# A change to a kernel

A Trainium2 kernel in raw Bass. Each change is traced through the code before it is run; then its result is given, and at the end why.

## The inputs

From the reference program:

~~~python
D_MODEL = 1024
BATCH = 1
SEQ = 256
DEPTH = 1
SSM_EXPAND = 2
D_INNER = SSM_EXPAND * D_MODEL
SSM_HEAD_DIM = 64
SSM_HEADS = D_INNER // SSM_HEAD_DIM
SSM_GROUPS = 4
SSM_STATE = 128
SSM_CONV = 4
SSM_CHUNK = 128
D_CONV = D_INNER + 2 * SSM_GROUPS * SSM_STATE
ATT_HEADS = 16
ATT_HEAD_DIM = 64
ATT_KV_GROUPS = 4
ATT_HPG = ATT_HEADS // ATT_KV_GROUPS
ATT_WIDTH = ATT_HEADS * ATT_HEAD_DIM
KV_WIDTH = ATT_KV_GROUPS * ATT_HEAD_DIM
CMP_BLOCK = 32
CMP_STRIDE = 16
CMP_HIDDEN = 256
SLC_BLOCK = 64
SLC_TOPK = 16
WINDOW = 512
ATT_Q_BLOCK = 64
FORCE_BONUS = 1000.0
N_BRANCH = 2
EPS = 1e-6
NEG_INF = -1e30
IN_SIZES = (D_INNER, D_CONV, SSM_HEADS, ATT_WIDTH, 6 * KV_WIDTH, 3 * ATT_HEADS, ATT_WIDTH, N_BRANCH * D_MODEL)
IN_SPLITS = tuple(int(v) for v in np.cumsum(IN_SIZES)[:-1])
IN_TOTAL = int(sum(IN_SIZES))
kernel_name = 'hybrid_ssd_nsa_griffin_block'
_drawn_inputs = setup_inputs
def setup_inputs(seed: int = 0) -> dict:
    key = jax.random.key(seed)
    ks = jax.random.split(key, 24)
    nl = DEPTH
    def nrm(k, shape, sd):
        return jax.random.normal(k, shape, jnp.float32) * sd
    dt0 = jnp.exp(jax.random.uniform(ks[9], (nl, SSM_HEADS), jnp.float32, math.log(1e-3), math.log(1e-1)))
    fan_cmp = CMP_BLOCK * ATT_HEAD_DIM
    return {
        'x': nrm(ks[0], (BATCH, SEQ, D_MODEL), 1.0),
        'c': nrm(ks[1], (BATCH, D_MODEL), 1.0),
        'w_ada': nrm(ks[2], (nl, D_MODEL, 3 * D_MODEL), 0.5 * D_MODEL ** -0.5),
        'b_ada': nrm(ks[3], (nl, 3 * D_MODEL), 0.01),
        'g_pre': 1.0 + nrm(ks[4], (nl, D_MODEL), 0.05),
        'g_post': 1.0 + nrm(ks[5], (nl, D_MODEL), 0.05),
        'w_in': nrm(ks[6], (nl, D_MODEL, IN_TOTAL), D_MODEL ** -0.5),
        'conv_w': nrm(ks[7], (nl, SSM_CONV, D_CONV), SSM_CONV ** -0.5),
        'conv_b': nrm(ks[8], (nl, D_CONV), 0.01),
        'dt_bias': dt0 + jnp.log(-jnp.expm1(-dt0)),
        'a_log': jnp.log(jax.random.uniform(ks[10], (nl, SSM_HEADS), jnp.float32, 1.0, 16.0)),
        'd_skip': 1.0 + nrm(ks[11], (nl, SSM_HEADS), 0.1),
        'g_ssm_norm': 1.0 + nrm(ks[12], (nl, D_INNER), 0.05),
        'w_ssm_out': nrm(ks[13], (nl, D_INNER, D_MODEL), D_INNER ** -0.5),
        'cmp_pos_k': nrm(ks[14], (nl, CMP_BLOCK, ATT_HEAD_DIM), 0.1),
        'cmp_w1_k': nrm(ks[15], (nl, fan_cmp, CMP_HIDDEN), fan_cmp ** -0.5),
        'cmp_w2_k': nrm(ks[16], (nl, CMP_HIDDEN, ATT_HEAD_DIM), CMP_HIDDEN ** -0.5),
        'cmp_pos_v': nrm(ks[17], (nl, CMP_BLOCK, ATT_HEAD_DIM), 0.1),
        'cmp_w1_v': nrm(ks[18], (nl, fan_cmp, CMP_HIDDEN), fan_cmp ** -0.5),
        'cmp_w2_v': nrm(ks[19], (nl, CMP_HIDDEN, ATT_HEAD_DIM), CMP_HIDDEN ** -0.5),
        'w_nsa_out': nrm(ks[20], (nl, ATT_WIDTH, D_MODEL), ATT_WIDTH ** -0.5),
        'w_out': nrm(ks[21], (nl, D_MODEL, D_MODEL), D_MODEL ** -0.5),
    }
def setup_inputs(seed=0):
    import zlib
    import numpy as np
    out = dict(_drawn_inputs(seed))
    spreads = {}
    factors = {'b_ada': 4.38,
     'conv_b': 8.0,
     'd_skip': 2.923,
     'g_ssm_norm': 2.891,
     'cmp_pos_k': 64.0,
     'cmp_pos_v': 6.157,
     'cmp_w1_k': 5.192,
     'cmp_w2_k': 5.071}
    for name, (base, spread) in spreads.items():
        noise = np.random.default_rng([zlib.crc32(name.encode()), seed]).standard_normal(out[name].shape)
        drawn = base * np.exp(spread * noise) if base else spread * noise
        out[name] = jnp.asarray(drawn.astype(out[name].dtype))
    for name, factor in factors.items():
        out[name] = (out[name] * factor).astype(out[name].dtype)
    return out
~~~

## The kernel

This version passes the check below. Parts that the changes do not touch are left out, as marked.

~~~python
import math
import numpy as np
import concourse.bass as bass
from concourse import mybir
P = 128
SEQ, D_MODEL = 256, 1024
D_INNER, SSM_HEADS, HEAD_DIM, SSM_GROUPS, STATE, CHUNK = 2048, 32, 64, 4, 128, 128
ATT_HEADS, KV_GROUPS, HPG = 16, 4, 4
CMP_BLOCK, CMP_STRIDE, CMP_HIDDEN = 32, 16, 256
N_CMP = (SEQ - CMP_BLOCK) // CMP_STRIDE + 1
EPS = 1e-6
NEG = -1e30
KT = D_MODEL // P
# ... lines 14 to 16 left out
TPG = 4
# ... lines 18 to 29 left out
def weight_units():
    units = [("dtg", 0, 0)]
    units += [("b", j, 0) for j in range(4)] + [("c", j, 0) for j in range(4)]
    for g in range(SSM_GROUPS):
        units += [("x", TPG * g + j, 0) for j in range(TPG)] + [("z", TPG * g + j, 0) for j in range(TPG)]
    units += [("kc", j, 0) for j in range(2)] + [("vc", j, 0) for j in range(2)]
# ... lines 36 to 50 stand in the diff
        after.setdefault(u, []).extend(steps)
    put(2, ("dtT", 0))
    put(6, ("acs", 0))
# ... lines 54 to 56 left out
    for g in range(SSM_GROUPS):
# ... lines 58 to 61 left out
        put(b + 3, ("st", g))
        put(b + 4, ("y", 4 * g), ("y", 4 * g + 1), ("seg", 2 * g + 1))
        put(b + 5, ("ea", 2 * g + 1))
# ... lines 65 to 73 stand in the diff
    put(54, ("hidT", 1))
    put(55, ("kcp", 0))
# ... lines 76 to 114 stand in the diff
    HAPPENS[_s] = _seen.get(_s[0], 0)
    _seen[_s[0]] = HAPPENS[_s] + 1
    if _s[0] in T_STEPS:
        for _n in range(2 if _s[0] == "pt" else 1):
            T_IDX[_s + (_n,)] = len(T_IDX)
    if _s[0] in ("seg", "sc"):
        S_IDX[_s] = len(S_IDX)
    if _s[0] in ("y", "pv"):
        Y_IDX[_s] = len(Y_IDX)
TH_IDX, _pending = {}, None
for _kind, _j, _part in UNITS:
    if _part != LAST_PART.get(_kind, 0):
        continue
    if _kind in CONV or _pending:
# ... lines 129 to 131 left out
    if _kind in CONV:
        _pending = (_kind, _j)
    elif _kind in ("z", "za", "w1k", "w1v"):
        TH_IDX[(_kind, _j)] = len(TH_IDX)
# ... lines 136 to 139 left out
for _name, _n in (("c", KT), ("conv_w", 96), ("conv_b", 24), ("dt_bias", 1), ("g_pre", 8), ("g_post", 8), ("b_ada", 24),
                  ("g_ssm", 16), ("d_skip", 16), ("a_log", SSM_HEADS), ("pos_k", 32), ("pos_v", 32),
                  ("w2k", 256), ("w2v", 128)):
    _par(_name, _n)
CST = {}
# ... lines 145 to 155 stand in the diff
    def place(name, shape, dt, at=None):
        size = (int(np.prod(shape[1:])) * (2 if dt == bf16 else 4) + 63) // 64 * 64
        off = cursor[0] if at is None else at
        if at is None:
            cursor[0] += size
        return nc.alloc_sbuf_tensor_at(name, shape, dt, offset=off)
# ... lines 162 to 164 left out
    RAW = place("w_raw", [P, RAW_SLOTS, 1024], f32)
# ... lines 166 to 168 left out
    CS = place("consts", [P, CST["end"][1]], f32)
    IDB = place("ident_bf16", [P, P], bf16)
    MSL = place("mask_sl_bf16", [P, P], bf16)
    MQK = place("mask_qk_bf16", [P, P], bf16)
# ... lines 173 to 178 stand in the diff
    F0 = place("dt_gate_T", [P, SEQ], f32)
# ... lines 180 to 197 left out
    q_at = cursor[0]
# ... lines 199 to 202 left out
    over_at = cursor[0]
    kb = 1024
    assert over_at + 48 * kb <= 229344, over_at
    ADA = place("w_ada_shift_scale", [P, KT, 2048], f32, at=z_at)
    XT = place("x_T", [P, KT, SEQ], f32, at=over_at)
# ... lines 208 to 243 left out
    ALQ = place("alibi_q", [P, ATT_HEADS * SEQ], bf16, at=over_at + 36 * kb)
    ALK = place("alibi_k", [P, 2, SEQ], bf16, at=over_at + 47 * kb)
# ... lines 246 to 248 left out
    MH = place("merged_hi", [P, 8, SEQ], f32r, at=z_at)
# ... lines 250 to 260 stand in the diff
        return PR[:, a + lo:(b if hi is None else a + hi)]
    def cst(name, lo=0, hi=None):
        a, b = CST[name]
# ... lines 264 to 267 left out
    YB = [nc.alloc_psum_tensor(f"y{i}", [P, 512], f32) for i in range(2)]
    sems = {}
    def sem(name):
        if name not in sems:
            sems[name] = nc.alloc_semaphore(name)
# ... lines 273 to 280 stand in the diff
        for n in ("g_free", "t_full", "t_free", "s_full", "s_free", "y_full", "y_free"))
    consts_made, zeros = sem("consts_made"), sem("zeros")
    cw_ready, sqx_done, ssx_full, varx_done, rx_done, ada_full, rows_done, modT_full, h_f32, h_hi, h_ready = map(
        sem, ("cw_ready", "sqx", "ssx_full", "varx", "rx", "ada_full", "rows", "modT_full", "h_f32", "h_hi_done", "h_ready"))
    abs_done, dt_exp, dt_u, dt_ln, a_exp, gate_tanh, adt_done, hi4_done, cols_ready = map(
        sem, ("abs", "dt_exp", "dt_u", "dt_ln", "a_exp", "gate_tanh", "adt", "hi4", "cols_ready"))
    conv_acc, th_full, gated = map(sem, ("conv_acc_s", "th_full", "gated"))
    xds_done, mv_done, ce_done, ypre_done, ysq_done, rn_done, ynf_done, ynh_done, yn_done = map(
        sem, ("xds", "mv", "ce", "ypre", "ysq", "rn", "ynf", "ynh", "yn"))
    mm_done = [sem("mm0"), sem("mm1")]
# ... lines 291 to 298 stand in the diff
    def conv_src(kind, j):
# ... lines 300 to 302 left out
    def wait_small_full(eng, key):
        eng.wait_ge(t_full[T_IDX[key] % 2], T_IDX[key] // 2 + 1)
    def wait_small_out(eng, key):
        eng.wait_ge(t_free[T_IDX[key] % 2], T_IDX[key] // 2 + 1)
# ... lines 307 to 322 left out
    def wait_y_full(eng, key):
        eng.wait_ge(y_full[Y_IDX[key] % 2], Y_IDX[key] // 2 + 1)
    def wait_y_out(eng, key):
        eng.wait_ge(y_free[Y_IDX[key] % 2], Y_IDX[key] // 2 + 1)
    def finished_tile(u):
        kind, j, part = UNITS[u]
        return (kind, j) if part == LAST_PART.get(kind, 0) else None
    def compress_blocks(eng, e, b):
# ... lines 331 to 333 left out
        for g in range(KV_GROUPS):
            rows = slice(64 * (g % 2), 64 * (g % 2) + 64)
            kv = KVC[rows, 2 * b + g // 2, :].rearrange("p (j r n) -> p n r j", r=8, n=2)
            for n in range(2):
                for half in range(2):
                    r = PR[rows, pos + 16 * half + n:pos + 16 * half + 16:2].unsqueeze(2).to_broadcast([64, 8, N_CMP])
                    e.tensor_tensor(BLK[64 * n:64 * n + 64, b, 8 * half:8 * half + 8, N_CMP * g:N_CMP * (g + 1)],
                                    kv[:, n, :, half:half + N_CMP], r, ALU.add).then_inc(blk_done[b], 1)
                    if b:
                        eng.wait_ge(blk_done[b], 4 * g + 2 * n + half + 1)
# ... lines 344 to 356 stand in the diff
                        sp.wait_ge(lo_ready, SPLIT_IDX[v] + 1)
# ... lines 358 to 372 stand in the diff
                sp.dma_start(out[:, m, :], OUT[:, m, :]).then_inc(out_done, 16)
            sp.wait_ge(out_done, 8 * 16)
        @block.tensor
        def _(pe):
            ident = cst("ident")
            pe.wait_ge(cst_in_s, 16)
            pe.wait_ge(sqx_done, 1)
            for k in range(KT):
                last = nc.tensor.matmul(YB[0][:, 0:SEQ], cst("ones"), SQX[:, k, :], start=(k == 0), stop=(k == KT - 1))
            last.then_inc(ssx_full, 1)
            pe.wait_ge(par_in_s, 16)
# ... lines 384 to 390 left out
            pe.wait_ge(zeros, 1)
# ... lines 392 to 398 stand in the diff
                    pe.wait_ge(t_free[n % 2], n // 2)
                return TB[n % 2]
            def end_small(ins, key):
                ins.then_inc(t_full[T_IDX[key] % 2], 1)
# ... lines 403 to 408 stand in the diff
                    wait_tile_out(pe, tiles[tile - 2])
                raw = RAW[:, u % RAW_SLOTS, :]
                if kind in NATIVE:
                    b = 0 if kind == "w1k" else 1
                    pe.wait_ge(w_in[u % RAW_SLOTS], 16 * (u // RAW_SLOTS + 1))
# ... lines 414 to 419 left out
                    last.then_inc(native_mm, 1)
                    return
                n = SPLIT_IDX[u]
                if kind == "ssm":
                    hi, lo, k0, parts = YNH, YNL, 8 * part, 2
                    if j == 0:
# ... lines 426 to 433 stand in the diff
                    hi, lo, k0, parts = HH, HL, 0, 1
# ... lines 435 to 440 stand in the diff
                    w_lo = WL[:, n % LO_SLOTS, P * k:P * k + P]
                    first, end = (k == 0 and part == 0), (k == KT - 1 and part == parts - 1)
# ... lines 443 to 446 left out
            for step in STEPS:
# ... lines 448 to 450 left out
                elif what == "dtT":
# ... lines 452 to 454 left out
                    for c in range(2):
                        last = nc.tensor.transpose(bank[:, P * c:P * c + P], F0[:, P * c:P * c + P], ident)
                    end_small(last, key)
                elif what == "acs":
# ... lines 459 to 464 stand in the diff
                    last = nc.tensor.matmul(bank[:, 256:256 + SSM_HEADS], cst("tri_strict"), ADT4[:, 0, 0, :],
                                            start=True, stop=True)
                    end_small(last, key)
                elif what == "bt":
                    key = step + (0,)
                    bank = begin_small(key)
                    pe.wait_ge(gated, TH_IDX[("b", 3)] + 1)
# ... lines 472 to 547 left out
                        last = nc.tensor.matmul(bank[:, 0:SEQ], cst("ones"), SQ[:, t, :], start=(t == 0), stop=(t == TPG - 1))
# ... lines 549 to 637 left out
                elif what == "pv":
                    n = Y_IDX[step]
                    bank = YB[n % 2]
                    if n >= 2:
# ... lines 642 to 647 stand in the diff
                        wait_small_out(pe, ("pt", h, 0))
                        wait_small_out(pe, ("pt", h, 1))
                    nc.tensor.matmul(bank[:, 0:SEQ], VC[:, g, i % 2, :], PCT[:, g, :], start=True, stop=False,
                                     skip_group_check=True)
                    for b in range(2):
                        for kt in range(2):
                            for k in range(2):
                                src = PT[:, k, b, 0:SEQ] if kt == 0 else PT[:, k, b, SEQ:SEQ + P]
# ... lines 656 to 675 stand in the diff
                elif what == "osq":
                    if i == 0:
                        wait_y_out(pe, ("pv", 6))
                        wait_y_out(pe, ("pv", 7))
                    wait_tile_out(pe, ("out", i))
                    last = nc.tensor.matmul(YB[0][:, 0:SEQ], cst("ones"), SQO[:, i % 2, :], start=(i == 0), stop=(i == 7))
                    last.then_inc(osq_full, 1)
        @block.scalar
        def _(act):
            def split_hi(n):
                u = SPLIT_UNITS[n]
                act.wait_ge(w_in[u % RAW_SLOTS], 16 * (u // RAW_SLOTS + 1))
                if n >= HI_SLOTS:
                    act.wait_ge(unit_mm, n - HI_SLOTS + 1)
                nc.scalar.copy(WH[:, n % HI_SLOTS, :], RAW[:, u % RAW_SLOTS, :]).then_inc(hi_ready, 1)
# ... lines 691 to 696 left out
            def read_out(tile):
# ... lines 698 to 743 left out
                elif kind == "nsa":
                    act.wait_ge(mf_done, j + 1)
                    nc.scalar.copy(MH[:, j, :], MTMP[:, j % 2, 1, :]).then_inc(mh_done, 1)
                elif kind == "out":
                    nc.scalar.copy(OUT[:, j, :], bank)
                    if j >= 2:
                        act.wait_ge(osq_full, j - 1)
                    nc.scalar.activation(SQO[:, j % 2, :], bank, ACT.Square).then_inc(g_free[t % 2], 1)
            act.wait_ge(x_in, 16)
            nc.scalar.activation(SQX[:], XT[:], ACT.Square).then_inc(sqx_done, 1)
            act.wait_ge(par_in_s, 16)
# ... lines 755 to 760 stand in the diff
                nc.scalar.copy(ROWS[32 * j:32 * j + 1, :], SB[0][32 * j:32 * j + 1, :]).then_inc(rows_done, 1)
# ... lines 762 to 779 stand in the diff
                    read_out(done)
                elif what == "dtT":
                    wait_small_full(act, key)
                    nc.scalar.copy(DTT[:], bank[:, 0:2 * P].rearrange("p (c f) -> p c f", c=2)).then_inc(release, 1)
# ... lines 784 to 813 left out
                elif what == "ea":
# ... lines 815 to 817 left out
                    nc.scalar.activation(EA[:].rearrange("p j l -> p (j l)"), bank[:, :], ACT.Exp).then_inc(release, 1)
                elif what == "ysq":
                    act.wait_ge(ypre_done, TPG * (i + 1))
                    if i >= 1:
                        wait_small_full(act, ("ssq", i - 1, 0))
                    nc.scalar.activation(SQ[:], Z[:, TPG * i:TPG * (i + 1), :], ACT.Square).then_inc(ysq_done, 1)
# ... lines 824 to 830 stand in the diff
                    wait_small_full(act, key)
                    if i == 0:
                        nc.scalar.mul(HIDK[:].rearrange("p k n -> p (k n)"), bank[:, 0:120], 0.5).then_inc(release, 1)
                    else:
                        act.wait_ge(zeros, 2)
# ... lines 836 to 838 left out
                        last.then_inc(release, 1)
# ... lines 840 to 843 left out
                elif what == "vcp":
                    wait_small_full(act, key)
                    act.wait_ge(zeros, 3)
                    for hh in range(4):
                        rows = slice(32 * hh, 32 * hh + 32)
                        last = nc.scalar.copy(VC[rows, :, hh // 2, 64 * (hh % 2):64 * (hh % 2) + 64],
                                              bank[rows, 0:256].rearrange("p (g d) -> p g d", g=KV_GROUPS))
                    last.then_inc(release, 1)
                elif what == "vt":
                    wait_small_full(act, key)
                    nc.scalar.copy(V[:, i, :, :, :].rearrange("p k g d -> p (k g d)"), bank[:, :]).then_inc(release, 1)
                elif what == "cs":
                    act.wait_ge(cs_sub, 1)
                    nc.scalar.activation(CSW[:], CSW[:], ACT.Exp).then_inc(cs_exp, 1)
# ... lines 858 to 865 stand in the diff
                        act.wait_ge(max_done, 2 * i + qt + 1)
# ... lines 867 to 872 left out
                elif what == "pt":
                    wait_small_full(act, key)
                    if i >= 2:
                        wait_y_full(act, ("pv", i // 2 - 1))
                    nc.scalar.copy(PT[:, i % 2, :, 0:SEQ], bank[:, :].rearrange("p (b q) -> p b q", b=2)).then_inc(release, 1)
# ... lines 878 to 889 stand in the diff
        def _(dve):
            count = [0]
            def link(ins):
                count[0] += 1
                ins.then_inc(dve_seq, 1)
                dve.wait_ge(dve_seq, count[0])
            def split_lo(n):
                u = SPLIT_UNITS[n]
                dve.wait_ge(hi_ready, n + 1)
                if n >= LO_SLOTS:
                    dve.wait_ge(unit_mm, n - LO_SLOTS + 1)
                nc.vector.tensor_tensor(WL[:, n % LO_SLOTS, :], RAW[:, u % RAW_SLOTS, :], WH[:, n % HI_SLOTS, :],
                                        ALU.subtract).then_inc(lo_ready, 1)
# ... lines 903 to 909 left out
            def read_out(tile):
# ... lines 911 to 915 left out
                if kind in CONV:
                    ci, col = conv_index(kind, j), conv_src(kind, j)
                    dve.wait_ge(conv_acc, ci + 1)
                    for tap in (2, 1, 0):
                        s = 3 - tap
                        ins = nc.vector.scalar_tensor_tensor(ACC[:, ci % 2, s:SEQ], GB[t % 2][:, 0:SEQ - s],
# ... lines 922 to 939 left out
                    gate(tile, HID[0:60, int(kind == "w1v"), :], GB[t % 2][0:60, 0:CMP_HIDDEN], 60)
                elif kind in ("ks", "kw"):
                    br = int(kind == "kw")
                    for half in range(2):
                        for dup in range(2):
                            dve.wait_ge(kh_done, 8 * br + 4 * j + 4)
                            rows = slice(64 * dup, 64 * dup + 64)
# ... lines 947 to 958 left out
                elif kind == "nsa":
# ... lines 960 to 965 left out
                    nc.vector.tensor_tensor(MTMP[:, j % 2, 1, :], MTMP[:, j % 2, 0, :], YS[:, j, :], ALU.add).then_inc(mf_done, 1)
                    for m in ([j - 1] if j else []) + ([7] if j == 7 else []):
                        dve.wait_ge(mh_done, m + 1)
                        nc.vector.tensor_tensor(ML[:, m, :], MTMP[:, m % 2, 1, :], MH[:, m, :], ALU.subtract).then_inc(ml_done, 1)
            dve.wait_ge(par_in_s, 16)
            nc.vector.tensor_scalar(CW[:], PR[:, PAR["conv_w"][0]:PAR["conv_b"][1]], 0.5, None, ALU.mult).then_inc(cw_ready, 1)
            dve.wait_ge(ssx_full, 1)
            nc.vector.tensor_scalar(RX[:, 0, :], YB[0][:, 0:SEQ], 1.0 / D_MODEL, EPS, ALU.mult, ALU.add).then_inc(varx_done, 1)
# ... lines 974 to 979 stand in the diff
                                         par("b_ada", 0, 16).rearrange("p (j m) -> p j m", j=4), ALU.add))
            link(nc.vector.scalar_tensor_tensor(AB[:, 0:8], MOD[:, 8:16], 1.0, par("g_pre"), ALU.add, ALU.mult))
            for k in range(KT):
                nc.vector.tensor_scalar(XT[:, k, :], XT[:, k, :], AB[:, k:k + 1], MOD[:, k:k + 1], ALU.mult,
                                        ALU.add).then_inc(h_f32, 1)
                if k >= 1:
                    dve.wait_ge(h_hi, k)
# ... lines 987 to 1003 stand in the diff
                    read_out(done)
                elif what == "dtT":
# ... lines 1006 to 1010 left out
                    nc.vector.tensor_scalar(DTW[:, 3], DTW[:, 2], 1.0, None, ALU.add).then_inc(dt_u, 1)
# ... lines 1012 to 1025 left out
                elif what == "acs":
                    dve.wait_ge(hi4_done, 1)
                    dve.wait_ge(consts_made, 7)
                    acs = bank[:, 0:2 * P].rearrange("p (c l) -> p c l", c=2)
# ... lines 1030 to 1064 left out
                elif what == "yn":
# ... lines 1066 to 1071 left out
                    nc.vector.scalar_tensor_tensor(YT[:, i % 2, :], Z[:, i, :], par("g_ssm", i, i + 1), RN[:, 1, :], ALU.mult,
                                                   ALU.mult).then_inc(ynf_done, 1)
                elif what == "ynlo":
                    dve.wait_ge(ynh_done, i + 1)
                    nc.vector.tensor_tensor(YNL[:, i, :], YT[:, i % 2, :], YNH[:, i, :], ALU.subtract).then_inc(yn_done, 1)
                elif what == "blk" and i == 0:
                    compress_blocks(dve, nc.vector, 0)
                elif what == "kcp":
                    dve.wait_ge(kch_done, 1)
                    nc.vector.tensor_tensor(KCL[:, :, 0:N_CMP], bank[:, 0:60].rearrange("p (g j) -> p g j", g=KV_GROUPS),
# ... lines 1082 to 1087 stand in the diff
                    wait_small_out(dve, key)
                    link(nc.vector.tensor_reduce(CSM[:, 0], CSW[:], AX.X, ALU.max))
                    nc.vector.tensor_tensor(CSW[:], CSW[:], CSM[:, 0].unsqueeze(3).to_broadcast([P, 2, ATT_HEADS, 16]),
                                            ALU.subtract).then_inc(cs_sub, 1)
                elif what == "cs2":
                    dve.wait_ge(cs_exp, 1)
                    dve.wait_ge(zeros, 6)
# ... lines 1095 to 1119 left out
                elif what == "pt":
# ... lines 1121 to 1124 left out
                    if i < 2:
                        wait_small_full(dve, ("ct", 1, 0))
# ... lines 1127 to 1129 left out
                elif what == "pv":
                    n = Y_IDX[step]
                    wait_y_full(dve, step)
                    dve.wait_ge(gated, TH_IDX[("za", i)] + 1)
                    nc.vector.tensor_tensor(ZA[:, i, :], ZA[:, i, :], YB[n % 2][:, 0:SEQ], ALU.mult).then_inc(y_free[n % 2], 1)
# ... lines 1135 to 1145 stand in the diff
            dve.wait_ge(rf_done, 1)
            link(nc.vector.reciprocal(RF[:, 1, :], RF[:, 0, :]))
            dve.wait_ge(xr_in, 16)
# ... lines 1149 to 1159 left out
        def _(pool):
            made = [0]
            def link(ins):
                made[0] += 1
                ins.then_inc(pool_seq, 1)
                pool.wait_ge(pool_seq, made[0])
            nc.gpsimd.memset(ROWS[:], 0.0).then_inc(zeros, 1)
            pool.wait_ge(zeros, 1)
            for n, (ap, value) in enumerate(((ST[0:64].bitcast(f32), 1.0), (TP[64:128], -1.0), (ONZ[0:64].bitcast(f32), 1.0),
                                             (ONZ[64:128].bitcast(f32), 0.0))):
# ... lines 1170 to 1175 stand in the diff
            def moving_rows(quad):
# ... lines 1177 to 1180 left out
            for step in STEPS:
# ... lines 1182 to 1210 left out
                elif what == "blk" and i == 0:
                    nc.gpsimd.memset(HVR[:], 0.0).then_inc(zeros, 1)
                elif what == "blk":
                    compress_blocks(pool, nc.gpsimd, 1)
# ... lines 1215 to 1226 stand in the diff
    onehot = (i[:, None] % SSM_HEADS == np.arange(SSM_HEADS)[None, :]).astype(f)
    slopes = (2.0 ** (-8.0 * np.arange(1, ATT_HEADS + 1) / ATT_HEADS)).astype(f)
    t = np.arange(SEQ).reshape(2, P).T
    end = np.arange(16) * CMP_STRIDE + CMP_BLOCK - 1
# ... lines 1231 to 1237 left out
    consts = np.concatenate([np.asarray(parts[n], f).reshape(P, -1) for n in CST if n != "end"], axis=1)
# ... lines 1239 to 1245 left out
    alibi_q = np.zeros((P, ATT_HEADS, SEQ), np.uint16)
    alibi_k = np.zeros((P, 2, SEQ), np.uint16)
    pos = np.arange(SEQ, dtype=f)
    for n, bits in enumerate(bf16_bits(np.repeat(slopes[:, None], SEQ, 1).copy())):
        alibi_q[n] = bits
        alibi_k[n] = (pos.view(np.uint32) >> 16).astype(np.uint16)[None, :]
# ... lines 1252 to 1258 stand in the diff
    def cols(v, n):
        return v.reshape(n, P).T
# ... lines 1261 to 1263 left out
    w_in = w["w_in"][0]
# ... lines 1265 to 1270 left out
    dtg[:, GATE_ROW:GATE_ROW + 48] = w_in[:, OFF_GATE:OFF_GATE + 48]
    tiles["dtg"] = tile_of(dtg)
    ssm = tile_of(w["w_ssm_out"][0])
# ... lines 1274 to 1283 stand in the diff
            wpack[u] = tiles[kind][j].reshape(P, 1024)
    dt_bias = np.zeros((P, 1), f)
# ... lines 1286 to 1288 left out
    parts = {"c": cols(w["c"][0], KT), "conv_w": w["conv_w"][0].reshape(4, 24, P).transpose(2, 1, 0).reshape(P, 96),
             "conv_b": cols(w["conv_b"][0], 24), "dt_bias": dt_bias, "g_pre": cols(w["g_pre"][0], 8),
             "g_post": cols(w["g_post"][0], 8), "b_ada": cols(w["b_ada"][0], 24), "g_ssm": cols(w["g_ssm_norm"][0], 16),
             "d_skip": cols(np.repeat(w["d_skip"][0], HEAD_DIM), 16), "a_log": np.repeat(w["a_log"], P, 0),
             "pos_k": pos["cmp_pos_k"], "pos_v": pos["cmp_pos_v"],
# ... lines 1294 to 1303 stand in the diff
    nc = bacc.Bacc("TRN2", target_bir_lowering=False, num_devices=1)
    arrays, args = {}, []
    for name, a in lay_out(inputs).items():
        a = np.ascontiguousarray(a)
        arrays[f"in_{name}"] = a
        args.append(nc.dram_tensor(f"in_{name}", a.shape, mybir.dt.from_np(a.dtype), kind="ExternalInput").ap())
# ... lines 1310 to 1314 left out
~~~

## The check

Each version is built for the chip and then run in the instruction-level simulator with its race detector on. The run must end, and the outputs must be finite and agree with the reference within bounds. A version can fail by a data race, a semaphore race, a deadlock, NaN or inf, wrong values, a read of memory that it has not written, or a refusal by the build. The simulator fills memory that was never written with NaN and refuses most reads of bytes that still belong to an earlier tile.

## Change 1, to the kernel above

~~~diff
--- before.py
+++ after.py
@@ -36,15 +36,17 @@
     units += [("w1k", 0, part) for part in range(4)] + [("w1v", 0, part) for part in range(4)]
     for kind in ("ks", "vs", "kw", "vw"):
         units += [(kind, j, 0) for j in range(2)]
-    units += [("q", j, 0) for j in range(8)] + [("za", j, 0) for j in range(8)]
+    for j in range(8):
+        units += [("q", j, 0), ("ag", 0, j)]
+    units += [("za", j, 0) for j in range(8)]
     units += [("mg", j, 0) for j in range(16)]
     units += [("ssm", j, part) for j in range(8) for part in range(2)]
     units += [("nsa", j, 0) for j in range(8)] + [("out", j, 0) for j in range(8)]
     return units
 UNITS = weight_units()
-NATIVE = ("w1k", "w1v")
+NATIVE = ("w1k", "w1v", "ag")
 CONV = ("b", "c", "x")
-LAST_PART = {"w1k": 3, "w1v": 3, "ssm": 1}
+LAST_PART = {"w1k": 3, "w1v": 3, "ssm": 1, "ag": 8}
 def schedule():
     after = {}
     def put(u, *steps):
@@ -65,9 +67,10 @@
         put(b + 7, ("y", 4 * g + 2), ("y", 4 * g + 3))
         put(b + 8, ("ysq", g))
         put(b + 9, ("ssq", g))
-        for j in range(TPG):
-            put(b + 11 + j, ("yn", TPG * g + j))
-            put(b + 12 + j, ("ynlo", TPG * g + j))
+        for j in range(TPG + 2):
+            for ahead, name in ((2, "ynlo"), (1, "ynhi"), (0, "yn")):
+                if 0 <= j - ahead < TPG:
+                    put(b + 11 + j, (name, TPG * g + j - ahead))
     put(43, ("blk", 0))
     put(45, ("blk", 1))
     put(51, ("hidT", 0))
@@ -76,39 +79,45 @@
     put(56, ("vcp", 0))
     put(58, ("vt", 0))
     put(62, ("vt", 1))
-    put(70, ("cs", 0))
-    put(72, ("cs2", 0))
-    put(75, ("ct", 0))
-    put(76, ("ct", 1))
+    za = UNITS.index(("za", 0, 0))
+    put(za, ("agR", 0))
+    put(za + 1, ("agT", 0))
+    put(za + 1, ("cs", 0))
+    put(za + 3, ("cs2", 0))
+    put(za + 5, ("ct", 0))
+    put(za + 6, ("ct", 1))
     for h in range(ATT_HEADS):
-        put(73 + 2 * h, ("sc", h))
-        put(74 + 2 * h, ("ps", h))
-        put(76 + 2 * h, ("pt", h))
+        put(za + 2 + 2 * h, ("sc", h))
+        put(za + 3 + 2 * h, ("ex", h))
+        put(za + 4 + 2 * h, ("ps", h))
+        put(za + 6 + 2 * h, ("pt", h))
     for p in range(ATT_HEADS // 2):
-        put(79 + 4 * p, ("pv", p))
-        put(max(95, 80 + 4 * p) + (0 if p < 7 else 0), ("osp", p))
-    put(112, ("adag", 0))
-    put(113, ("adagT", 0))
-    for m in range(8):
-        put(118 + m if m < 7 else 124, ("osq", m) if m < 7 else ("none", 0))
+        put(za + 10 + 4 * p, ("pv", p))
+        put(max(za + 26, za + 11 + 4 * p), ("osp", p))
+    out0 = UNITS.index(("out", 0, 0))
+    for m in range(7):
+        put(out0 + 1 + m, ("osq", m))
     steps = []
     for u in range(len(UNITS)):
         steps.append(("gemm", u))
         steps += after.get(u, [])
-    steps.append(("flush", 0))
-    steps.append(("osq", 7))
-    return [s for s in steps if s[0] != "none"]
-STEPS = schedule()
+    steps += [("flush", 0), ("osq", 7)]
+    late = []
+    for u in range(len(UNITS)):
+        late += [("gemm", u)] + after.get(u - 1, [])
+    late += [("flush", 0)] + after.get(len(UNITS) - 1, [])
+    return steps, late
+STEPS, LATE_STEPS = schedule()
 SPLIT_IDX, NATIVE_IDX, TILE_IDX = {}, {}, {}
 for _u, (_kind, _j, _part) in enumerate(UNITS):
     if _kind in NATIVE:
         NATIVE_IDX[_u] = len(NATIVE_IDX)
     else:
         SPLIT_IDX[_u] = len(SPLIT_IDX)
-    if _part == 0:
+    if _part == 0 and _kind != "ag":
         TILE_IDX[(_kind, _j)] = len(TILE_IDX)
 SPLIT_UNITS = sorted(SPLIT_IDX)
-T_STEPS = ("dtT", "acs", "bt", "cb", "xt", "ea", "st", "ssq", "hidT", "kcp", "vcp", "vt", "cs", "ct", "pt", "adag", "adagT")
+T_STEPS = ("dtT", "acs", "bt", "cb", "xt", "ea", "st", "ssq", "hidT", "kcp", "vcp", "vt", "cs", "ct", "pt", "agT")
 T_IDX, S_IDX, Y_IDX, HAPPENS = {}, {}, {}, {}
 _seen = {}
 for _s in STEPS:
@@ -145,11 +154,12 @@
 def _cst(name, n):
     CST[name] = (CST["end"][1] if "end" in CST else 0, (CST["end"][1] if "end" in CST else 0) + n)
     CST["end"] = (0, CST[name][1])
-for _name, _n in (("ident", P), ("tri", P), ("tri_strict", P), ("ones", P), ("mask_sl", P), ("mask_qk", P),
+for _name, _n in (("ident", P), ("ones", P), ("tri", P), ("tri_strict", P), ("mask_sl", P), ("mask_qk", P),
                   ("onehot", SSM_HEADS), ("bias_c", 2 * 16 * 16), ("valid_c", 2 * 16)):
     _cst(_name, _n)
-RAW_SLOTS, HI_SLOTS, LO_SLOTS = 6, 3, 3
-def build(nc, xT, par_in, cst_in, alibi_q, alibi_k, w_ada1, w_ada2, wpack, out):
+RAW_SLOTS, HI_SLOTS, LO_SLOTS = 4, 4, 4
+AHEAD = LO_SLOTS - 1
+def build(nc, xT, par_in, cst_in, alibi_q, alibi_k, w_ada1, wpack, out):
     f32, f32r, bf16 = mybir.dt.float32, mybir.dt.float32r, mybir.dt.bfloat16
     ALU, ACT, AX = mybir.AluOpType, mybir.ActivationFunctionType, mybir.AxisListType
     cursor = [(nc.sbuf_base + 63) // 64 * 64]
@@ -173,6 +183,7 @@
     CW = place("conv_half", [P, 120], f32)
     MOD = place("mod", [P, 16], f32)
     AB = place("ada_scale", [P, 16], f32)
+    GG = place("gate_times_g", [P, 2, 8], f32)
     GATE = place("att_gate", [P, 2, ATT_HEADS, 3], f32)
     SM = place("softmax_small", [P, 2, 4, 4], f32)
     ys_at = cursor[0]
@@ -250,11 +261,9 @@
     ML = place("merged_lo", [P, 8, SEQ], f32r, at=z_at + 8 * kb)
     MTMP = place("merge_tmp", [P, 2, 2, SEQ], f32, at=over_at + 16 * kb)
     SQO = place("out_sq", [P, 2, SEQ], f32, at=over_at + 20 * kb)
-    ROWS2 = place("ada_gate_rows", [P, 256], f32, at=over_at + 22 * kb)
-    GG = place("gate_times_g", [P, 2, 8], f32, at=over_at + 23 * kb)
+    ROWS2 = place("ada_gate_rows", [P, 256], f32, at=over_at + 4 * kb)
     RF = place("rstd_out", [P, 2, SEQ], f32, at=over_at + 24 * kb)
     XR = place("x_residual", [P, 8, SEQ], f32, at=over_at + 28 * kb)
-    ADA2 = place("w_ada_gate", [P, KT, 1024], f32, at=q_at)
     OUT = place("out_T", [P, 8, SEQ], f32, at=q_at - 8 * kb)
     def par(name, lo=0, hi=None):
         a, b = PAR[name]
@@ -273,8 +282,8 @@
         return sems[name]
     ada_in = [sem(f"ada_in{k}") for k in range(KT)]
     w_in = [sem(f"w_in{r}") for r in range(RAW_SLOTS)]
-    par_in_s, cst_in_s, x_in, al_in, al2_in, ada2_in, xr_in, out_done = map(
-        sem, ("params_in", "consts_in", "x_in", "alibi_in", "alibi2_in", "ada2_in", "xr_in", "out_done"))
+    par_in_s, cst_in_s, cst2_in_s, x_in, al_in, al2_in, xr_in, out_done = map(
+        sem, ("params_in", "consts_in", "consts2_in", "x_in", "alibi_in", "alibi2_in", "xr_in", "out_done"))
     hi_ready, lo_ready, unit_mm, native_mm = map(sem, ("hi_ready", "lo_ready", "unit_mm", "native_mm"))
     g_free, t_full, t_free, s_full, s_free, y_full, y_free = (
         [sem(f"{n}{b}") for b in range(2)]
@@ -291,8 +300,8 @@
     blk_done = [sem("blk0"), sem("blk1")]
     kch_done, kh_done, qh_done, cs_sub, cs_exp, pc_done, max_done, p_done, oh_done, o_split = map(
         sem, ("kch", "kh", "qh", "cs_sub", "cs_exp", "pc", "max", "p", "oh", "o_split"))
-    mf_done, mh_done, ml_done, osq_full, varf_done, rf_done, fin_done = map(
-        sem, ("mf", "mh", "ml", "osq_full", "varf", "rf", "fin"))
+    rows2_done, mf_done, mh_done, ml_done, osq_full, varf_done, rf_done, fin_done = map(
+        sem, ("rows2", "mf", "mh", "ml", "osq_full", "varf", "rf", "fin"))
     dve_seq, act_seq, pool_seq = sem("dve_seq"), sem("act_seq"), sem("pool_seq")
     def conv_index(kind, j):
         return {"b": j, "c": 4 + j, "x": 8 + j}[kind]
@@ -344,13 +353,18 @@
     with nc.Block() as block:
         @block.sync
         def _(sp):
+            early = 2 * P
             sp.dma_start(PR[:], par_in).then_inc(par_in_s, 16)
-            sp.dma_start(XT[:], xT).then_inc(x_in, 16)
+            sp.dma_start(CS[:, 0:early], cst_in[:, 0:early]).then_inc(cst_in_s, 16)
             for k in range(KT):
                 sp.dma_start(ADA[:, k, :], w_ada1[:, k, :]).then_inc(ada_in[k], 16)
                 if k == 1:
-                    sp.dma_start(CS[:], cst_in).then_inc(cst_in_s, 16)
-            for u in range(len(UNITS)):
+                    sp.dma_start(XT[:], xT).then_inc(x_in, 16)
+                if k == KT - 2:
+                    sp.dma_start(RAW[:, 0, :], wpack[0]).then_inc(w_in[0], 16)
+            sp.dma_start(RAW[:, 1, :], wpack[1]).then_inc(w_in[1], 16)
+            sp.dma_start(CS[:, early:CST["end"][1]], cst_in[:, early:CST["end"][1]]).then_inc(cst2_in_s, 16)
+            for u in range(2, len(UNITS)):
                 if u >= RAW_SLOTS:
                     v = u - RAW_SLOTS
                     if v in SPLIT_IDX:
@@ -358,15 +372,13 @@
                     else:
                         sp.wait_ge(native_mm, NATIVE_IDX[v] + 1)
                 sp.dma_start(RAW[:, u % RAW_SLOTS, :], wpack[u]).then_inc(w_in[u % RAW_SLOTS], 16)
-                if u == 66:
+                if u == UNITS.index(("q", 0, 0)):
                     wait_small_full(sp, ("vcp", 0, 0))
-                    sp.wait_ge(gated, TH_IDX[("x", 15)] + 1)
-                    sp.dma_start(ALQ[:].bitcast(mybir.dt.uint16), alibi_q).then_inc(al_in, 16)
-                    sp.dma_start(ALK[:].bitcast(mybir.dt.uint16), alibi_k).then_inc(al2_in, 16)
-                if u == 110:
-                    sp.wait_ge(s_full[1], len(S_IDX))
+                    sp.wait_ge(zeros, 8)
+                    sp.dma_start(ALQ[0:6].bitcast(mybir.dt.uint16), alibi_q).then_inc(al_in, 16)
+                    sp.dma_start(ALK[0:6].bitcast(mybir.dt.uint16), alibi_k).then_inc(al2_in, 16)
+                if u == UNITS.index(("out", 0, 0)):
                     wait_y_out(sp, ("pv", 7))
-                    sp.dma_start(ADA2[:], w_ada2).then_inc(ada2_in, 16)
                     sp.dma_start(XR[:], xT).then_inc(xr_in, 16)
             for m in range(8):
                 sp.wait_ge(fin_done, m + 1)
@@ -392,7 +404,6 @@
             for m in range(4):
                 last = nc.tensor.transpose(SB[1][:, P * m:P * m + P], ROWS[:, P * m:P * m + P], ident)
             last.then_inc(modT_full, 1)
-            pe.wait_ge(h_ready, KT)
             def begin_small(key):
                 n = T_IDX[key]
                 if n >= 2:
@@ -403,6 +414,15 @@
             tiles = list(TILE_IDX)
             def weight_unit(u):
                 kind, j, part = UNITS[u]
+                if kind == "ag":
+                    if part == 0:
+                        wait_y_out(pe, ("y", 15))
+                    pe.wait_ge(w_in[u % RAW_SLOTS], 16 * (u // RAW_SLOTS + 1))
+                    for q in range(4):
+                        last = nc.tensor.matmul(YB[1][32 * q:32 * q + 1, 0:256], par("c", part, part + 1),
+                                                RAW[:, u % RAW_SLOTS, 256 * q:256 * q + 256], start=(part == 0), stop=(part == KT - 1))
+                    last.then_inc(native_mm, 1)
+                    return
                 tile = TILE_IDX[(kind, j)]
                 bank = GB[tile % 2]
                 if part == 0 and tile >= 2:
@@ -426,8 +446,6 @@
                         pe.wait_ge(yn_done, 8 * (part + 1))
                 elif kind == "nsa":
                     hi, lo, k0, parts = OH, OL, 0, 1
-                    if j == 0:
-                        pe.wait_ge(o_split, 8)
                 elif kind == "out":
                     hi, lo, k0, parts = MH, ML, 0, 1
                 else:
@@ -435,6 +453,10 @@
                 pe.wait_ge(hi_ready, n + 1)
                 pe.wait_ge(lo_ready, n + 1)
                 for k in range(KT):
+                    if u == 0:
+                        pe.wait_ge(h_ready, k + 1)
+                    if kind == "nsa" and j == 0:
+                        pe.wait_ge(o_split, k + 1)
                     if kind == "out" and j == 0:
                         pe.wait_ge(ml_done, k + 1)
                     w_hi = WH[:, n % HI_SLOTS, P * k:P * k + P]
@@ -459,6 +481,7 @@
                     key = step + (0,)
                     bank = begin_small(key)
                     pe.wait_ge(adt_done, 1)
+                    pe.wait_ge(cst2_in_s, 16)
                     for c in range(2):
                         nc.tensor.matmul(bank[:, P * c:P * c + P], ADT4[:, c, :, :].rearrange("p r h -> p (r h)"),
                                          cst("tri"), start=True, stop=True)
@@ -642,6 +665,7 @@
                         pe.wait_ge(y_free[n % 2], n // 2)
                     g = (2 * i) // HPG
                     if i == 0:
+                        pe.wait_ge(rows2_done, 4)
                         wait_small_out(pe, ("ct", 0, 0))
                         wait_small_out(pe, ("ct", 1, 0))
                     for h in (2 * i, 2 * i + 1):
@@ -656,20 +680,10 @@
                                 last = nc.tensor.matmul(bank[64 * k:64 * k + 64, P * kt:SEQ], V[:, b, kt, g, :], src,
                                                         start=False, stop=(b == 1 and kt == 1), skip_group_check=True)
                     last.then_inc(y_full[n % 2], 1)
-                elif what == "adag":
-                    key = step + (0,)
-                    bank = begin_small(key)
-                    pe.wait_ge(ada2_in, 16)
-                    for k in range(KT):
-                        for j in range(4):
-                            last = nc.tensor.matmul(bank[32 * j:32 * j + 1, 0:256], par("c", k, k + 1),
-                                                    ADA2[:, k, 256 * j:256 * j + 256], start=(k == 0), stop=(k == KT - 1))
-                    end_small(last, key)
-                elif what == "adagT":
-                    key = step + (0,)
-                    bank = begin_small(key)
-                    wait_small_out(pe, ("adag", 0, 0))
-                    pe.wait_ge(zeros, 7)
+                elif what == "agT":
+                    key = step + (0,)
+                    bank = begin_small(key)
+                    pe.wait_ge(rows2_done, 4)
                     for m in range(2):
                         last = nc.tensor.transpose(bank[:, P * m:P * m + P], ROWS2[:, P * m:P * m + P], ident)
                     end_small(last, key)
@@ -755,6 +769,7 @@
             nc.scalar.activation(AEX[:], par("a_log"), ACT.Exp).then_inc(a_exp, 1)
             act.wait_ge(varx_done, 1)
             nc.scalar.activation(RX[:, 0, :], RX[:, 0, :], ACT.Sqrt).then_inc(rx_done, 1)
+            split_hi(0)
             act.wait_ge(zeros, 1)
             act.wait_ge(ada_full, 1)
             for j in range(4):
@@ -762,18 +777,18 @@
             for k in range(KT):
                 act.wait_ge(h_f32, k + 1)
                 nc.scalar.copy(HH[:, k, :], XT[:, k, :]).then_inc(h_hi, 1)
-            for n in range(2):
+            for n in range(1, AHEAD):
                 split_hi(n)
             act.wait_ge(cw_ready, 1)
             done = None
-            for step in STEPS:
+            for step in LATE_STEPS:
                 what, i = step
                 key = step + (0,)
                 bank = TB[T_IDX[key] % 2] if key in T_IDX else None
                 release = t_free[T_IDX[key] % 2] if key in T_IDX else None
                 if what == "gemm":
-                    if i + 2 in SPLIT_IDX:
-                        split_hi(SPLIT_IDX[i + 2])
+                    if i + AHEAD in SPLIT_IDX:
+                        split_hi(SPLIT_IDX[i + AHEAD])
                     read_out(done)
                     done = finished_tile(i)
                 elif what == "flush":
@@ -824,7 +839,7 @@
                 elif what == "ssq":
                     wait_small_out(act, key)
                     nc.scalar.activation(RN[:, 0, :], RN[:, 0, :], ACT.Sqrt).then_inc(rn_done, 1)
-                elif what == "yn":
+                elif what == "ynhi":
                     act.wait_ge(ynf_done, i + 1)
                     nc.scalar.copy(YNH[:, i, :], YT[:, i % 2, :]).then_inc(ynh_done, 1)
                 elif what == "hidT":
@@ -858,8 +873,8 @@
                 elif what == "ct":
                     wait_small_full(act, key)
                     nc.scalar.copy(PCT[:, 2 * i:2 * i + 2, :].rearrange("p g q -> p (g q)"), bank[:, :]).then_inc(release, 1)
-                elif what == "sc":
-                    n, k = S_IDX[step], i % 2
+                elif what == "ex":
+                    n, k = S_IDX[("sc", i)], i % 2
                     if i >= 2:
                         wait_small_full(act, ("pt", i - 2, 1))
                     for qt in range(2):
@@ -878,12 +893,11 @@
                 elif what == "osp":
                     wait_y_out(act, ("pv", i))
                     nc.scalar.copy(OH[:, i, :], ZA[:, i, :]).then_inc(oh_done, 1)
-                elif what == "adag":
-                    wait_small_full(act, key)
+                elif what == "agR":
                     act.wait_ge(zeros, 7)
+                    act.wait_ge(native_mm, NATIVE_IDX[UNITS.index(("ag", 0, KT - 1))] + 1)
                     for j in range(4):
-                        last = nc.scalar.copy(ROWS2[32 * j:32 * j + 1, :], bank[32 * j:32 * j + 1, 0:256])
-                    last.then_inc(release, 1)
+                        nc.scalar.copy(ROWS2[32 * j:32 * j + 1, :], YB[1][32 * j:32 * j + 1, 0:256]).then_inc(rows2_done, 1)
             act.wait_ge(varf_done, 1)
             nc.scalar.activation(RF[:, 0, :], RF[:, 0, :], ACT.Sqrt).then_inc(rf_done, 1)
         @block.vector
@@ -974,6 +988,7 @@
             dve.wait_ge(rx_done, 1)
             link(nc.vector.reciprocal(RX[:, 1, :], RX[:, 0, :]))
             link(nc.vector.tensor_tensor(XT[:], XT[:], RX[:, 1, :].unsqueeze(1).to_broadcast([P, KT, SEQ]), ALU.mult))
+            split_lo(0)
             dve.wait_ge(modT_full, 1)
             rows = SB[1][:, :].rearrange("p (m j r) -> p j m r", m=4, j=4)[:, :, :, 0]
             link(nc.vector.tensor_tensor(MOD[:].rearrange("p (j m) -> p j m", j=4), rows,
@@ -987,17 +1002,17 @@
                     nc.vector.tensor_tensor(HL[:, k - 1, :], XT[:, k - 1, :], HH[:, k - 1, :], ALU.subtract).then_inc(h_ready, 1)
             dve.wait_ge(h_hi, KT)
             nc.vector.tensor_tensor(HL[:, KT - 1, :], XT[:, KT - 1, :], HH[:, KT - 1, :], ALU.subtract).then_inc(h_ready, 1)
-            for n in range(2):
+            for n in range(1, AHEAD):
                 split_lo(n)
             done = None
-            for step in STEPS:
+            for step in LATE_STEPS:
                 what, i = step
                 key = step + (0,)
                 bank = TB[T_IDX[key] % 2] if key in T_IDX else None
                 release = t_free[T_IDX[key] % 2] if key in T_IDX else None
                 if what == "gemm":
-                    if i + 2 in SPLIT_IDX:
-                        split_lo(SPLIT_IDX[i + 2])
+                    if i + AHEAD in SPLIT_IDX:
+                        split_lo(SPLIT_IDX[i + AHEAD])
                     read_out(done)
                     done = finished_tile(i)
                 elif what == "flush":
@@ -1082,6 +1097,7 @@
                                             KCH[:, :, 0:N_CMP], ALU.subtract).then_inc(release, 1)
                 elif what == "cs":
                     wait_small_full(dve, key)
+                    dve.wait_ge(cst2_in_s, 16)
                     sc = bank[:, :].rearrange("p (t h j) -> p t h j", t=2, h=ATT_HEADS)
                     nc.vector.tensor_tensor(CSW[:], sc, cst("bias_c").rearrange("p (t h j) -> p t h j", t=2, h=ATT_HEADS),
                                             ALU.add).then_inc(release, 1)
@@ -1135,11 +1151,12 @@
                 elif what == "osp":
                     dve.wait_ge(oh_done, i + 1)
                     nc.vector.tensor_tensor(OL[:, i, :], ZA[:, i, :], OH[:, i, :], ALU.subtract).then_inc(o_split, 1)
-                elif what == "adagT":
+                elif what == "agT":
                     wait_small_full(dve, key)
                     rows = bank[:, 0:2 * P].rearrange("p (m j r) -> p j m r", m=2, j=4)[:, :, :, 0]
-                    link(nc.vector.tensor_tensor(GG[:, 0, :].rearrange("p (j m) -> p j m", j=4), rows,
-                                                 par("b_ada", 16, 24).rearrange("p (j m) -> p j m", j=4), ALU.add))
+                    nc.vector.tensor_tensor(GG[:, 0, :].rearrange("p (j m) -> p j m", j=4), rows,
+                                            par("b_ada", 16, 24).rearrange("p (j m) -> p j m", j=4), ALU.add).then_inc(release, 1)
+                    wait_small_out(dve, key)
                     link(nc.vector.tensor_tensor(GG[:, 1, :], GG[:, 0, :], par("g_post"), ALU.mult))
             dve.wait_ge(osq_full, 8)
             nc.vector.tensor_scalar(RF[:, 0, :], YB[0][:, 0:SEQ], 1.0 / D_MODEL, 4.0 * EPS, ALU.mult, ALU.add).then_inc(varf_done, 1)
@@ -1170,6 +1187,7 @@
                 nc.gpsimd.memset(ap, value).then_inc(consts_made, 1)
                 pool.wait_ge(consts_made, n + 1)
             pool.wait_ge(cst_in_s, 16)
+            pool.wait_ge(cst2_in_s, 16)
             nc.gpsimd.tensor_copy(IDB[:], cst("ident")).then_inc(consts_made, 1)
             nc.gpsimd.tensor_copy(MSL[:], cst("mask_sl")).then_inc(consts_made, 1)
             nc.gpsimd.tensor_copy(MQK[:], cst("mask_qk")).then_inc(consts_made, 1)
@@ -1215,12 +1233,16 @@
                     nc.gpsimd.memset(VC[:], 0.0).then_inc(zeros, 1)
                     nc.gpsimd.memset(KCH[:].bitcast(f32), 0.0).then_inc(zeros, 1)
                     nc.gpsimd.memset(KCL[:].bitcast(f32), 0.0).then_inc(zeros, 1)
-                elif what == "cs":
-                    pool.wait_ge(ynf_done, 16)
+                elif what == "vt" and i == 0:
+                    wait_small_full(pool, ("vcp", 0, 0))
+                    wait_y_full(pool, ("y", 15))
+                    wait_y_full(pool, ("y", 14))
+                    pool.wait_ge(yn_done, 16)
                     nc.gpsimd.memset(PC[:], 0.0).then_inc(zeros, 1)
-                elif what == "osp" and i == 7:
-                    wait_y_full(pool, ("pv", 7))
                     nc.gpsimd.memset(ROWS2[:], 0.0).then_inc(zeros, 1)
+                    pool.wait_ge(gated, TH_IDX[("w1v", 0)] + 1)
+                    nc.gpsimd.memset(ALK[:], 0.0)
+                    nc.gpsimd.memset(ALQ[:], 0.0).then_inc(zeros, 1)
 def host_constants():
     f = np.float32
     i = np.arange(P)
@@ -1252,7 +1274,7 @@
     for n, bits in enumerate(bf16_bits((-slopes[:, None] * pos[None, :]).astype(f))):
         alibi_q[3 + n] = bits
         alibi_k[3 + n] = np.uint16(0x3F80)
-    return consts, alibi_q.reshape(P, -1), alibi_k
+    return consts, alibi_q.reshape(P, -1)[0:6], alibi_k[0:6]
 def lay_out(inputs):
     w = {k: np.asarray(v) for k, v in inputs.items()}
     f = np.float32
@@ -1274,10 +1296,13 @@
     tiles["nsa"], tiles["out"] = tile_of(w["w_nsa_out"][0]), tile_of(w["w_out"][0])
     w1 = {k: w[n][0].reshape(16, 2, 64, CMP_HIDDEN).transpose(1, 2, 0, 3).reshape(P, 4, 1024)
           for k, n in (("w1k", "cmp_w1_k"), ("w1v", "cmp_w1_v"))}
+    ada = w["w_ada"][0].reshape(KT, P, 3 * D_MODEL).transpose(1, 0, 2)
     wpack = np.empty((len(UNITS), P, 1024), f)
     for u, (kind, j, part) in enumerate(UNITS):
         if kind in w1:
             wpack[u] = w1[kind][:, part]
+        elif kind == "ag":
+            wpack[u] = ada[:, part, 2048:3072]
         elif kind == "ssm":
             wpack[u] = ssm[j][:, 8 * part:8 * part + 8].reshape(P, 1024)
         else:
@@ -1294,10 +1319,9 @@
              "w2k": np.concatenate([w2["cmp_w2_k"]] * 2, 2).reshape(P, 256), "w2v": w2["cmp_w2_v"].reshape(P, 128)}
     params = np.concatenate([parts[n] for n in PAR if n != "end"], axis=1)
     xT = w["x"][0].T.reshape(KT, P, SEQ).transpose(1, 0, 2)
-    ada = w["w_ada"][0].reshape(KT, P, 3 * D_MODEL).transpose(1, 0, 2)
     consts, alibi_q, alibi_k = host_constants()
     return {"xT": xT, "params": params, "consts": consts, "alibi_q": alibi_q, "alibi_k": alibi_k,
-            "w_ada1": ada[:, :, 0:2048], "w_ada2": ada[:, :, 2048:3072], "wpack": wpack}
+            "w_ada1": ada[:, :, 0:2048], "wpack": wpack}
 def kernel(**inputs):
     import concourse.bacc as bacc
     from concourse.bass_utils import run_bass_kernel_spmd
~~~

### Trace

1. The hunks, in order:
- Units: `q` and `ag` interleave, `ag` becomes NATIVE, and `LAST_PART["ag"]=8`.
- Steps: `yn`/`ynhi`/`ynlo` split; attention steps re-based on `za`; `ex` and `agR`/`agT` added; a second order, `LATE_STEPS`.
- Constants: `ones` moves to second place; RAW/HI/LO slots 6/3/3 become 4/4/4; `AHEAD`=3; `w_ada2` and `ADA2` go.
- Memory: `GG` gets its own place, `ROWS2` moves to over_at+4 KiB.
- Semaphores: `cst2_in_s` and `rows2_done` added, `ada2_in` gone.
- SP: DMA order, split constants, six-row alibi loads, `XR` load at `out` 0.
- PE: `ag` accumulates in `YB[1]`, per-k `h_ready` and `o_split` waits, `agT`, `rows2_done` before pv 0.
- ACT, DVE: early split 0, the late order, `ynhi`, `ex`, `agR`, `agT` release.
- Pool: waits `cst2_in_s`; clears PC, ROWS2, ALK, ALQ at `vt` 0.
- Host: six alibi rows, `ag` tiles in `wpack`.

2. Unit numbers. dtg 0, b/c 1-8, x/z 9-40, kc/vc 41-44, w1k 45-48, w1v 49-52, ks..vw 53-60. q j is 61+2j, ag j is 62+2j (last 76), za 77-84, mg 85-100, ssm 101-116, nsa 117-124, out 125-132. The fixed step numbers up to 62 refer to units that did not move. `vt` 1 at 62 follows vw 1 at 60.

3. Does `ag` disturb tile numbering? `_part == 0 and _kind != "ag"` keeps it out of TILE_IDX. Its parts reach 7, never 8, so `finished_tile` gives None and TH_IDX skips it. `read_out(None)` already occurs at the first gemm, since `done = None`. Closed.

4. Slots. At gemm i, ACT splits n for unit i+3. In the plain range it waits `unit_mm >= n-3 = i`, that is units 0..i-1. First: n=0 is split early, 1 and 2 by `range(1, AHEAD)`, 3 at gemm 0 with no wait. n=4 at gemm 1 waits 1, unit 0. Middle: unit 53 has n=45 (eight natives skipped) and waits 42, units up to 41. RAW: SP loads 53 after v=49, native index 4, `native_mm >= 5`. ACT asks for it at gemm 50; PE finishes 49 once blk 1 is made by Pool at 45. Late: unit 77 waits for unit 73's `lo_ready`, done at DVE gemm 70. Closed.

5. Can the late order deadlock? ACT and DVE run gemm(u), then after[u-1]; PE runs gemm(u), then after[u]. ACT gemm(u) needs PE only through unit u-1, and PE reaches that after after[u-2], which ACT served before its gemm(u). PE's after[u] needs ACT past gemm(u+1), which asks only for unit u. PE's bank wait for tile u-2 is met by `read_out` at gemm(u-1). The relative order of small-bank steps is unchanged, so T_IDX counts agree.

6. The y norm. At j the order is ynlo j-2, ynhi j-1, yn j. DVE therefore reads YT[i%2] in ynlo(i-2) before yn(i) writes it, and yn(i) waits `yn_done >= i-1` for that read; ynlo waits `ynh_done >= i-1` for that tile, which also covers ACT's read. Next group's ssq is at b+17, past the last yn at b+14, so RN stays intact. Closed.

7. `ag` accumulation. Matmuls write `YB[1][32q, 0:256]`, start at part 0, stop at 7. By the Trainium skill's PSUM page the clearing region is bank × quadrant, and the four rows sit in four quadrants, so the starts do not clear each other. Can another group enter YB[1]? y 15 has index 15, bank 1, and `wait_y_out(pe, ("y", 15))` asks y_free[1] >= 8. pv 0 is index 16, bank 0; pv 1 is bank 1, after pv 0's `rows2_done >= 4`. ACT reads after `native_mm >= 16`, the last ag. No PE write overlaps that read.

8. agR and agT. ACT handles agR after gemm 78; PE waits for rows2_done in after[78], and ACT gemm 78 needs unit 77 only. DVE adds, increments `release` once, waits for it, then makes GG[1]. pv starts later. GG now has own bytes, 64 per partition; slots net to -8+4+4 = 0 KiB if WH and WL are 4-byte (their lines are left out), so growth is 64 bytes.

9. Attention. after[87] holds pt 2, ps 3, sc 4, pv 0. ACT's pt 2 waits `y_full` of pv 0, which stands later in the same list: a cycle? On PE, pt 2 needs the pt 1 banks free (step at 85); sc 4 needs sc 3's banks, released at ex 3 at 86; pv 0 needs only pt 0 and pt 1 out. None needs ACT's pt 2. Middle, p=3: pt 8 and pv 3 both at 99; pt 7 at 97. Last: pt 15 at 113, pv 7 at 115, osp 7 at 116, nsa at 117 waits `o_split` k+1, supplied by DVE after gemm 117. No cycle.
ex h at 80+2h waits full of pt(h-2,1), placed at 79+2h. ps h is at 81+2h, before pt h at 83+2h.

10. ex 0 is no longer ordered behind DVE's cs2: sc 0 at 79 gives the max, cs2 is at 80. Whether the exponentials share bytes with CSW or CSM turns on left-out placements; no printed line shows overlap.

11. Constants. ident and ones are columns 0-255 = `2 * P`; the host concatenates in CST order. tri on PE waits cst2 at acs; bias_c on DVE waits at cs, and cs2 follows; Pool waits before masks, and DVE's acs waits `consts_made` 7. Closed.

12. `zeros`: ROWS 1, HVR 2, VC/KCH/KCL 3-5, PC 6, ROWS2 7, ALQ 8. The waits 2, 3, 6, 7, 8 match. The ALK memset has no increment, yet SP overwrites ALK[0:6] after zeros 8. Is it finished? The skill's GPSIMD page says each core starts instruction N+1 after its share of N and that completion needs all eight cores with writes landed, so ALQ's completion covers ALK's. Different bytes are involved, so no cross-core read arises. Rows 6-127 are zeroed, rows 0-5 loaded; the second alibi loop starts at row 3, giving six rows for three pieces. SP waits at u=61 for vcp (56) and Pool's vt 0 (58), both reachable with units to 61 loaded.

13. Does ROWS2 at 4 KiB meet a live tenant? XT covers 0-8 KiB but is done before unit 0 ends. Other tenants are left out; Pool waits vcp full, y 14 and 15 full, yn_done 16, which is a full set for compression and SSM buffers. Later exponentials follow PE's agT through sc 0.

14. Opening. Unit 0 waits `h_ready` k+1; HL k is written after `h_hi`, so HH k is complete too. split_lo(0) waits hi_ready 1, given by ACT after the rx square root, before ACT waits on `ada_full`. No circular wait.

15. Tail. osq m is at 126+m; ACT's out j waits osq_full j-1, met by PE's osq j-2 at 124+j. out 7 is read at flush; osq 7 is last. XR loads after pv 7 is out, as its bytes need.

16. No fault follows from the printed lines. The riskiest new access is `ag` accumulating in YB[1] across units, closed by `wait_y_out(pe, ("y", 15))` and pv 0's `rows2_done`. What remains is hidden aliasing in the overlay area (steps 10, 13), which would be a data race. The forecast is a pass.

Verdict before the run: it passes the check (chance of passing: 77 in 100).

### Result

The version passed the check.

## Why change 1 passed

A near version deadlocked:

~~~text
DeadlockException: Deadlock detected!
simulate(): machine quiescent with 14 timeline(s) still parked — deadlock:
  Core 0: ACT waits for PE, PE waits for ACT.
  Core 0: ACT is stuck at I-5397 (TensorCopy, kernel.py:875): t_full1 (Sem127) is 18 and must be >= 19. PE I-2915 (Matmult, kernel.py:629) would add 1, but comes 4 instructions after I-2911, where PE is stuck; 16 more instructions would add to it.
  Core 0: PE is stuck at I-2911 (EventSemaphore, just before kernel.py:629): t_free1 (Sem129) is 17 and must be >= 18. ACT I-5397 (TensorCopy, kernel.py:875) would add 1, but ACT is stuck at it; 16 more instructions would add to it.
[cut]
~~~

From that version to this one:

~~~diff
--- before.py
+++ after.py
@@ -1155,6 +1155,7 @@
                     wait_small_full(dve, key)
                     rows = bank[:, 0:2 * P].rearrange("p (m j r) -> p j m r", m=2, j=4)[:, :, :, 0]
-                    link(nc.vector.tensor_tensor(GG[:, 0, :].rearrange("p (j m) -> p j m", j=4), rows,
-                                                 par("b_ada", 16, 24).rearrange("p (j m) -> p j m", j=4), ALU.add))
+                    nc.vector.tensor_tensor(GG[:, 0, :].rearrange("p (j m) -> p j m", j=4), rows,
+                                            par("b_ada", 16, 24).rearrange("p (j m) -> p j m", j=4), ALU.add).then_inc(release, 1)
+                    wait_small_out(dve, key)
                     link(nc.vector.tensor_tensor(GG[:, 1, :], GG[:, 0, :], par("g_post"), ALU.mult))
             dve.wait_ge(osq_full, 8)
~~~

The place most easily broken is the small-bank count. In the old kernel `adagT` ran after every `pt` and was the last user of a small bank, so its DVE `link(...)`, which increments only `dve_seq`, left no later user short. `agT` now stands before `cs`, `ct` and all `pt` steps, so its bank must be released. `.then_inc(release, 1)` does that, and `wait_small_out(dve, key)` then orders the `GG[:, 0, :]` read behind the write, in place of `link`.

The near version kept `link`. ACT is stuck in the `ct` copy needing `t_full1` >= 19, which is small index 37 (37 // 2 + 1). PE's `begin_small` for 37 needs `t_free1` >= 37 // 2 = 18. Indices 1, 3, ..., 35 are 18 users of bank 1. The order `agT`, `cs`, `ct` 0, `ct` 1 makes `ct` 0 index 37 and `agT` index 35, so the missing release gives 17, as the message says. After 37, the odd indices 39 to 69 supply the 16 further increments it lists.

The deciding rule is in the code: each small-bank user that has a later user on its bank must add exactly one to `t_free[n % 2]`, because `begin_small` waits for `n // 2`.

The trace in hindsight. The forecast was right. Step 8 decided it, noting that DVE "increments `release` once, waits for it"; step 5 covers the counts only briefly, and step 16 ranked the `YB[1]` accumulation as riskier.

Step 9 is false in "pv 0 needs only pt 0 and pt 1 out". The code also makes `pv` 0 wait for `rows2_done` 4, both `ct` releases and `y_free[0]` 8. These come earlier, so no cycle follows. Step 2 is false in "units that did not move" for number 62: unit 62 was `q` 1 and is now `ag` 0, so `vt` 1 follows `ag` 0. Both come after `vw` 1 at 60, so nothing breaks.

Step 9's score-bank release, the placements behind steps 10 and 13, and step 15's "as its bytes need" rested on left-out lines. The pass settles those aliasing doubts for the simulator; a chip was not run.

To carry over. When a step that uses a rotating bank moves from last place to before other users, check that its reader increments that bank's free semaphore exactly once and that a read after the write still waits on it.
